# A change to a kernel

A Trainium2 kernel in raw Bass. Each change is traced through the code before it is run; then its result is given, and at the end why.

## The inputs

From the reference program:

~~~python
D_MODEL = 1024
BATCH = 1
SEQ = 1024
DEPTH = 1
CONV_WIDTH = 3
D_CONV = D_MODEL
CONV_GROUPS = 16
RET_HEADS = 4
RET_QK_DIM = D_MODEL // RET_HEADS
RET_V_DIM = 2 * D_MODEL // RET_HEADS
D_RET_QK = RET_HEADS * RET_QK_DIM
D_RET_V = RET_HEADS * RET_V_DIM
CHUNK = 128
ROPE_BASE = 10000.0
EPS = 1e-6
SPLITS = (D_CONV, D_CONV, D_CONV, D_CONV, D_RET_QK, D_RET_QK, D_RET_V, D_RET_V, D_MODEL, D_MODEL)
D_IN = sum(SPLITS)
kernel_name = "hybrid_shortconv_retention_gated_merge"
_drawn_inputs = setup_inputs
def setup_inputs(seed: int = 0) -> dict:
    key = jax.random.key(seed)
    ks = jax.random.split(key, 10)
    f32 = jnp.float32
    x = jax.random.normal(ks[0], (BATCH, SEQ, D_MODEL), f32)
    norm_g = 1.0 + 0.01 * jax.random.normal(ks[1], (DEPTH, D_MODEL), f32)
    w_in = jax.random.normal(ks[2], (DEPTH, D_MODEL, D_IN), f32) * D_MODEL ** -0.5
    conv_w = jax.random.normal(ks[3], (DEPTH, CONV_WIDTH, D_CONV), f32) * CONV_WIDTH ** -0.5
    conv_b = 0.01 * jax.random.normal(ks[4], (DEPTH, D_CONV), f32)
    w_a_out = jax.random.normal(ks[5], (DEPTH, D_CONV, D_MODEL), f32) * D_CONV ** -0.5
    w_b_out = jax.random.normal(ks[6], (DEPTH, D_RET_V, D_MODEL), f32) * D_RET_V ** -0.5
    w_o = jax.random.normal(ks[7], (DEPTH, D_MODEL, D_MODEL), f32) * D_MODEL ** -0.5
    final_g = 1.0 + 0.01 * jax.random.normal(ks[8], (D_MODEL,), f32)
    return {"x": x, "norm_g": norm_g, "w_in": w_in, "conv_w": conv_w, "conv_b": conv_b,
            "w_a_out": w_a_out, "w_b_out": w_b_out, "w_o": w_o, "final_g": final_g}
def setup_inputs(seed=0):
    import zlib
    import numpy as np
    out = dict(_drawn_inputs(seed))
    spreads = {}
    factors = {'norm_g': 6.154, 'conv_b': 200.0, 'final_g': 200.0, 'w_b_out': 8.0}
    for name, (base, spread) in spreads.items():
        noise = np.random.default_rng([zlib.crc32(name.encode()), seed]).standard_normal(out[name].shape)
        drawn = base * np.exp(spread * noise) if base else spread * noise
        out[name] = __import__('jax').numpy.asarray(drawn.astype(out[name].dtype))
    for name, factor in factors.items():
        out[name] = (out[name] * factor).astype(out[name].dtype)
    return out
~~~

## The kernel

This version passes the check below. Parts that the changes do not touch are left out, as marked.

~~~python
from contextlib import ExitStack
import numpy as np
import concourse.bass as bass
from concourse import mybir
F32 = mybir.dt.float32
F32R = mybir.dt.float32r
BF16 = mybir.dt.bfloat16
ACT = mybir.ActivationFunctionType
ALU = mybir.AluOpType
P = 128
D = 1024
T = 1024
KT = D // P
TT = T // P
HALF = 512
HEADS = 4
QK = D // HEADS
# ... lines 18 to 20 left out
EPS = 1e-6
CONV = 3
# ... lines 23 to 29 stand in the diff
GROUPS = 20
# ... lines 31 to 39 stand in the diff
CONS_AT = WORK_AT + 20 * KB
TP_AT = (CONS_AT + 18 * KB, CONS_AT + 34 * KB)
# ... lines 42 to 47 stand in the diff
    return VALUE_UNITS + 7 * g + ORDER.index(product)
def before(order, product):
    earlier = [q for q in order[:order.index(product)] if (q in IN_X) == (product in IN_X)]
    return earlier[-1] if earlier else None
def sums_until(order, product):
    return len([q for q in order[:order.index(product) + 1] if q not in (1, 2)])
# ... lines 54 to 67 left out
AHEAD = 4
SILU_TILES = (44, 45, 46)
CONV_OUT, RET_OUT, OUTPUT = range(3)
# ... lines 71 to 74 left out
LAST_ORDERS = ((1, 2, 6, 5, 7, 3, 4), (1, 2, 6, 5, 7, 3, 4), ORDER)
IN_FIRST = (1, 6, 7, 4)
LAST_STARTS = ((1, 2, 6, 5), (1, 2, 6, 5), STARTS)
AT = (dict(a=(95,), oa=(99,), s=(95,), t=(99,), c=(32,), oc=(36,), e=(47,), oe=(51,), b=(55,), ob=(79,), od=(83,), d=(36,)),
# ... lines 79 to 111 left out
    order = LAST_ORDERS[group]
# ... lines 113 to 129 left out
    return rope, table.astype(np.float32), np.eye(P, dtype=np.float32)
def build(nc, x_t, columns, w_value, w_channel, w_last, x_rows, final_g, rope, tables, identity, out):
# ... lines 132 to 139 left out
    def sb(name, at, shape, dt=F32):
        return nc.alloc_sbuf_tensor_at(name, shape, dt, offset=at)
    def sem(name):
        return held.enter_context(nc.semaphore(name))
    ident = sb("ident", BASE, [P, P])
    ones = sb("ones", BASE + 512, [P, P])
    cols = sb("cols", BASE + 1024, [P, KT * (2 + CONV)])
    small = sb("small", BASE + 1184, [P, 64])
    rms_var, rms_scale, minus_half, eps = (small[:, n * TT:(n + 1) * TT] for n in range(4))
    psum = held.enter_context(nc.psum_tensor("psum", [P, 8, BANK], F32))
    slots = sb("slots", SLOTS_AT, [P, SLOTS, 2, 1024], F32R)
    hc = sb("hc", HC_AT, [P, 7, 2, 4, HALF], F32R)
    v_d, v_b, v_a, v_c = (sb(f"value_{r}", WORK_AT + n * 8 * KB, [P, 2, 1024]) for n, r in enumerate("dbac"))
    value_work = {"a": v_a, "b": v_b, "c": v_c, "d": v_d}
    value_first, value_v, value_v2, value_c11 = (
# ... lines 155 to 159 left out
    u_pad = sb("u_pad", CONS_AT, [P, T + CONV - 1])
    gate_z = sb("gate_z", CONS_AT + 4608, [P, T])
    taps = sb("taps", CONS_AT + 4608 + 4 * KB, [P, T])
    rope_sb = sb("rope_sb", CONS_AT, [P, 2, T])
# ... lines 164 to 179 stand in the diff
    o_rows = sb("o_rows", HC_AT + 27 * KB, [P, 2, V])
    scored = sb("scored", HC_AT + 31 * KB, [P, 2, P])
    v_parts = sb("v_parts", HC_AT + 32 * KB, [P, 2, 2, V], F32R)
    keys = sb("keys", HC_AT + 40 * KB, [P, 2, 2, QK], F32R)
# ... lines 184 to 188 left out
    last_slots = [sb(f"last_slot{n}", SLOTS_AT + t * 2 * KB, [P, 2, 2, HALF], F32R) for n, t in enumerate(SLOT_TILES)]
    unused_last = sb("unused_last", SLOTS_AT + UNUSED_TILE * 2 * KB, [P, 2 * HALF], BF16)
    square_sum, o_var, o_scale = (small[:, 44 + 4 * n:48 + 4 * n] for n in range(3))
    late_sum = small[:, 56:60]
# ... lines 193 to 201 stand in the diff
    summed = sem("summed")
    w_hi, w_ready, unit_done = sem("w_hi"), sem("w_ready"), sem("unit_done")
    value_kept, value_c11_kept, value_sum = sem("value_kept"), sem("value_c11_kept"), sem("value_sum")
    value_out = {r: sem(f"value_out_{r}") for r in ("c11", "c22", "c21", "c12")}
    first_kept, c11_read, sum_made = sem("first_kept"), sem("c11_read"), sem("sum_made")
    gate_sig, tp_out = sem("gate_sig"), [sem(f"tp_out{n}") for n in range(2)]
    z_sig, z_made, conv_step, y_made, y_out = (sem(n) for n in ("z_sig", "z_made", "conv_step", "y_made", "y_out"))
# ... lines 209 to 214 stand in the diff
    decayed, score_hi, key_hi, key_ready, score_ready = (
        sem(n) for n in ("decayed", "score_hi", "key_hi", "key_ready", "score_ready"))
    v_hi, v_ready = sem("v_hi"), sem("v_ready")
    state_new, state_hi, state_ready = sem("state_new"), sem("state_hi"), sem("state_ready")
    o_squared, o_var_made, o_scaled, o_kept, o_gated = (
        sem(n) for n in ("o_squared", "o_var_made", "o_scaled", "o_kept", "o_gated"))
# ... lines 221 to 232 left out
        sem(n) for n in ("early_summed", "last_summed", "last_hi", "last_ready", "last_done"))
# ... lines 234 to 236 left out
        sem(n) for n in ("final_in", "row_squared", "row_var", "row_scaled", "row_ready", "row_out"))
    def g_col(k):
        return cols[:, k:k + 1]
    def flat(a):
        return a.rearrange("p a b -> p (a b)")
    def banks(first, count=2):
# ... lines 243 to 254 stand in the diff
        one, two = min(one, two), max(one, two)
        return arena[:, one:two + 1:two - one, :]
# ... lines 257 to 261 left out
    def last_banks(group, product, i):
        at = last_bank(group, product) + 2 * i
        return psum[:, at:at + 2, :]
    def o_place(s):
        at, chunk = o_tile(s), s // HEADS % 4
# ... lines 267 to 271 left out
    def _(sp):
# ... lines 273 to 276 left out
        def load_value(vg, role, quadrant, i):
            sp.dma_start(value_work[role][:, i, :], w_value[vg, quadrant, i]).then_inc(value_in[role][i], 16)
        def store_value(vg, which, source, half):
            head = 2 * vg + (which[1] == "2")
            sp.dma_start(value_d[head, 4 * half:4 * half + 4].rearrange("n p e -> p n e"), source[:, :, :])\
# ... lines 282 to 319 stand in the diff
        a22_again(1)
# ... lines 321 to 327 stand in the diff
        load_work(0, "c", 1)
        for which, source_of, after, half in (("c22", value_v2, 7, 1), ("c12", value_first, 3, 1), ("c21", value_v, 4, 0)):
            sp.wait_ge(value_sum, 10 + 2 * sums_until(ORDER, after))
# ... lines 331 to 335 left out
        def gate_stores(g):
            n, m = GATES_B.stop if g >= QZS.stop else 0, g % 2
            count = 3 * (g - (QZS.stop - n if n else 0))
# ... lines 339 to 522 left out
        for role in ("oa", "ob"):
# ... lines 524 to 551 left out
    def _(pool):
        pool.memset(ones[:, :], 1.0).then_inc(ones_made, 1)
        pool.memset(minus_half, -0.5).then_inc(ones_made, 1)
        pool.memset(eps, EPS).then_inc(ones_made, 1)
# ... lines 556 to 562 stand in the diff
        def value_s1(vg):
            for i in range(2):
                loaded(vg, "b", i)
                loaded(vg, "d", i)
                nc.gpsimd.tensor_tensor(v_d[:, i, :], v_b[:, i, :], v_d[:, i, :], ALU.add).then_inc(summed, 1)
        def value_s3(vg):
            for i in range(2):
                loaded(vg, "a", i)
                nc.gpsimd.tensor_tensor(v_b[:, i, :], v_a[:, i, :], v_b[:, i, :], ALU.subtract).then_inc(summed, 1)
        def value_s2(vg):
            for i in range(2):
                pool.wait_ge(w_ready, unit_of(vg, 1, i) + 1)
                pool.wait_ge(summed, 8 * vg + i + 1)
                nc.gpsimd.tensor_tensor(v_a[:, i, :], v_d[:, i, :], v_a[:, i, :], ALU.subtract).then_inc(summed, 1)
        def value_s4(vg):
            for i in range(2):
                loaded(vg, "c", i)
# ... lines 580 to 585 stand in the diff
        def buffers(g):
            return [work[ROLES[g][r]][:, :] for r in "abcde"]
# ... lines 588 to 613 left out
        def conv_gate(g, j):
# ... lines 615 to 620 left out
            elif j == 1:
                pool.wait_ge(c11_read, g + 1)
                pool.wait_ge(sum_made, 5 * g + sums_until(ORDER, 4))
                nc.gpsimd.tensor_tensor(early, early, tp_v[m][:, 1, :], ALU.mult).then_inc(z_made, 1)
# ... lines 625 to 641 stand in the diff
        value_s4(1)
        s1(0)
# ... lines 644 to 688 left out
        def quarter(group, role, c=0):
            return tiles(AT[group][role][c], 4)
        def difference(group, dst, left, right, i):
            nc.gpsimd.tensor_tensor(part(group, dst, i), part(group, left, i), part(group, right, i), ALU.subtract)\
                .then_inc(early_summed, 1)
# ... lines 694 to 762 left out
    def _(act):
        def high(u):
            if u >= SLOTS:
                act.wait_ge(unit_done, u - SLOTS + 1)
# ... lines 767 to 779 stand in the diff
                role = {1: "a", 6: "a", 2: "c", 5: "e", 7: "b", 3: "a", 4: "d"}[product]
                if product in (1, 2, 4):
                    act.wait_ge(work_in[ROLES[g][role]], 16 * LOADED[g + 1][ROLES[g][role]])
                else:
# ... lines 784 to 823 stand in the diff
            act.wait_ge(unit_done, unit_at(g, 1) + 1)
            if g == 0:
                act.wait_ge(value_out["c12"], 32)
# ... lines 827 to 834 left out
        def c11(g):
# ... lines 836 to 987 left out
        def retention_begins():
            act.wait_ge(table_in, 16)
            act.wait_ge(unit_done, unit_at(GROUPS - 1, 2) + 1)
            v_high(0)
            score_high(0)
# ... lines 993 to 1029 stand in the diff
                value_c11_out(1)
            if u < VALUE_UNITS:
# ... lines 1032 to 1115 left out
    def _(dve):
        def low(u):
            dve.wait_ge(w_hi, u + 1)
# ... lines 1119 to 1187 stand in the diff
            dve.wait_ge(unit_done, unit_at(g, product) + 1)
            one, v, v2 = (flat(a[m][:, :, :]) for a in (tp_first, tp_v, tp_v2))
# ... lines 1190 to 1195 left out
            dst, src = {6: (v, one), 5: (v2, one), 7: (v2, v2), 3: (one, one), 4: (v, v)}[product]
# ... lines 1197 to 1306 left out
        def last_low(u):
# ... lines 1308 to 1310 left out
            nc.vector.tensor_tensor(slot[:, 1, :, :], pair_at(group, product, j), slot[:, 0, :, :].bitcast(F32),
                                    ALU.subtract).then_inc(last_ready, 1)
        def retention_begins():
# ... lines 1314 to 1378 stand in the diff
            if g == CONVS.start and p == 0:
                dve.wait_ge(w_ready, VALUE_UNITS)
                nc.vector.memset(u_pad[:, 0:CONV - 1], 0.0).then_inc(conv_step, 1)
            if 0 < g <= GROUPS:
                last = g - 1
# ... lines 1384 to 1482 left out
        def difference(group, dst, left, right, i, op=ALU.subtract):
            nc.vector.tensor_tensor(part(group, dst, i), part(group, left, i), part(group, right, i), op)\
                .then_inc(last_summed, 1)
# ... lines 1486 to 1606 left out
    def _(pe):
        def value_unit(u):
# ... lines 1609 to 1638 stand in the diff
            last.then_inc(unit_done, 1)
        def unit(g, product):
# ... lines 1641 to 1647 stand in the diff
            elif prior == 2:
                pe.wait_ge(c11_read, g + 1)
# ... lines 1650 to 1660 left out
            for q in range(2):
                bank = psum[:, set_at(g, product) + q, :]
                for j in range(4):
                    w = slice((4 * q + j) * P, (4 * q + j + 1) * P)
                    x_high, x_low = (hc[:, KEPT_AT[product], part, j, :] for part in range(2))
                    nc.tensor.matmul(bank, slot[:, 0, w], x_high, start=product in STARTS and j == 0, stop=False,
                                     skip_group_check=True)
# ... lines 1668 to 1685 stand in the diff
            if s >= 2:
                if s - 2 < UPDATES:
# ... lines 1688 to 1690 left out
            for d in range(2):
                q_high, q_low, k_high, k_low = (8 * b + n + d for n in (0, 2, 4, 6))
                start, stop = d == 0, d == 1
                if s < UPDATES:
                    both = bank[:, 0:d + 2:d + 1, :]
# ... lines 1696 to 1734 left out
        def transposed(s):
# ... lines 1736 to 1738 left out
            for e in range(ET):
                last = nc.tensor.transpose(psum[:, s % 2, e * P:(e + 1) * P], o_rows[:, s % 2, e * P:(e + 1) * P],
# ... lines 1741 to 1744 left out
            pe.wait_ge(sum_made, 5 * (GROUPS - 1))
            scores(0)
# ... lines 1747 to 1761 stand in the diff
                if g == GROUPS - 1 and product == 4:
# ... lines 1763 to 1820 left out
    for vg in range(VALUE_GROUPS):
# ... lines 1822 to 1875 left out
~~~

## The check

Each version is built for the chip and then run in the instruction-level simulator with its race detector on. The run must end, and the outputs must be finite and agree with the reference within bounds. A version can fail by a data race, a semaphore race, a deadlock, NaN or inf, wrong values, a read of memory that it has not written, or a refusal by the build. The simulator fills memory that was never written with NaN and refuses most reads of bytes that still belong to an earlier tile.

## Change 1, to the kernel above

~~~diff
--- before.py
+++ after.py
@@ -23,7 +23,7 @@
 BANK = 512
 KB = 1024
 ORDER = (1, 6, 2, 5, 7, 3, 4)
-FIRST_ORDER = (1, 2, 6, 7, 5, 4, 3)
+FIRST_ORDER = (1, 2, 7, 3, 6, 4, 5)
 IN_X = (1, 2, 7, 4)
 STARTS = (1, 6, 7)
 VALUE_GROUPS, VALUE_UNITS = 2, 28
@@ -31,9 +31,12 @@
 GATES_B, CONVS, QZS = range(0, 2), range(2, 10), range(10, 18)
 UNITS = VALUE_UNITS + 7 * GROUPS
 SLOTS = 3
-WARM_UP = 12
-MADE = (1, 2, 6, 7, 5, 3, 4)
-KEPT_AT = {1: 0, 6: 1, 2: 2, 5: 3, 7: 4, 3: 5, 4: 6}
+WARM_UP = 15
+KEPT_AT = {1: 1, 6: 0, 2: 2, 5: 3, 7: 4, 3: 5, 4: 6}
+RAW_AT = {1: 0, 2: 6, 7: 3, 3: 4}
+MADE = ("raw", 6, 4, 5, 1, 7, 2, 3)
+ROW_TILES = (4, 5, 6, 7, 0, 1, 2, 3)
+ROW_SLOTS = 3
 BASE = 16512
 SLOTS_AT = BASE + 1856
 WORK_AT = SLOTS_AT + SLOTS * 8 * KB
@@ -42,6 +45,8 @@
 HC_AT = CONS_AT + 50 * KB
 def order_of(vg):
     return ORDER if vg else FIRST_ORDER
+def first_bank(product):
+    return 4 if product in (1, 7, 6, 5) else 0
 def unit_of(vg, product, half):
     return 14 * vg + 2 * order_of(vg).index(product) + half
 def unit_at(g, product):
@@ -164,16 +169,19 @@
     turn_a, turn_b = ([sb(f"turn_{r}{n}", CONS_AT + (8 + 4 * n + 2 * m) * KB, [P, HALF]) for n in range(2)]
                       for m, r in enumerate("ab"))
     silu_sig = sb("silu_sig", CONS_AT + 16 * KB, [P, HALF])
-    raw_b11 = sb("raw_b11", HC_AT + 5 * 16 * KB, [P, 4, HALF])
-    raw_b12 = sb("raw_b12", HC_AT + 5 * 16 * KB + 8 * KB, [P, 4, HALF])
-    raw_b22 = sb("raw_b22", HC_AT + 6 * 16 * KB, [P, 4, HALF])
-    raw_t2 = sb("raw_t2", HC_AT + 6 * 16 * KB + 8 * KB, [P, 4, HALF])
-    raw_b21 = sb("raw_b21", TP_AT[0] + 16 * KB, [P, 4, HALF])
-    squares = sb("squares", TP_AT[0], [P, 2, 1024])
-    added = sb("added", TP_AT[0] + 8 * KB, [P, 1024])
-    diagonal = sb("diagonal", TP_AT[0] + 12 * KB, [P, TT, P])
+    def raw(name, area, low):
+        return sb(name, HC_AT + area * 16 * KB + low * 8 * KB, [P, 4, HALF])
+    raw_b12, raw_b11 = raw("raw_b12", 1, 0), raw("raw_b11", 1, 1)
+    raw_t3, raw_b21 = raw("raw_t3", 2, 0), raw("raw_b21", 2, 1)
+    raw_t2, raw_b22 = raw("raw_t2", 5, 0), raw("raw_b22", 5, 1)
+    first_s3 = sb("first_s3", HC_AT + 5 * 16 * KB, [P, 2, 1024])
     quadrants = (raw_b11, raw_b21, raw_b12, raw_b22)
-    source = {1: raw_b11, 2: raw_b21, 6: raw_t2, 7: raw_b12, 5: raw_b11, 3: raw_b22, 4: raw_b21}
+    source = {"raw": raw_t3, 6: raw_t2, 4: raw_t2, 5: raw_b12, 1: raw_b11, 7: raw_t3, 2: raw_b21, 3: raw_b22}
+    rows_of_x = [sb(f"rows_of_x{n}", TP_AT[0] + (8 + 4 * n) * KB, [P, D]) for n in range(ROW_SLOTS)]
+    unused_square = sb("unused_square", TP_AT[0] + 20 * KB, [P, D], BF16)
+    diagonal = sb("diagonal", CONS_AT + 12 * KB, [P, 4, P])
+    factors = sb("factors", CONS_AT + 14 * KB, [P, 2, HALF])
+    token_sum = small[:, 32:32 + TT]
     qk = sb("qk", HC_AT, [P, 8 * AHEAD + 1, P], F32R)
     v_raw = sb("v_raw", HC_AT + 33 * 512, [P, AHEAD, V])
     table = sb("table", HC_AT + 49 * 512, [P, HEADS, P + 4])
@@ -193,9 +201,10 @@
     consts_in = sem("consts_in")
     ones_made = sem("ones_made")
     x_in = [sem(f"x_in{n}") for n in range(8)]
-    squared, square_added, sums_full = sem("squared"), sem("square_added"), sem("sums_full")
-    var_made, rms_made, diag_made, factors_full = sem("var_made"), sem("rms_made"), sem("diag_made"), sem("factors_full")
-    h_made, t1_made, t_made = sem("h_made"), sem("t1_made"), sem("t_made")
+    squared, var_made, rms_made, diag_made = (sem(n) for n in ("squared", "var_made", "rms_made", "diag_made"))
+    factors_full, factors_kept = sem("factors_full"), sem("factors_kept")
+    b12_scaled, h_made, t_made = sem("b12_scaled"), sem("h_made"), sem("t_made")
+    kept_scaled, kept_added = sem("kept_scaled"), sem("kept_added")
     h_hi, h_ready = sem("h_hi"), sem("h_ready")
     value_in = {r: [sem(f"value_in_{r}{n}") for n in range(2)] for r in "abcd"}
     work_in = [sem(f"work_in{n}") for n in range(5)]
@@ -209,6 +218,10 @@
     rope_in, turn_step, turn_hi, turn_lo, turn_out = (
         sem(n) for n in ("rope_in", "turn_step", "turn_hi", "turn_lo", "turn_out"))
     silu_sig_made, silu_made = sem("silu_sig_made"), sem("silu_made")
+    def value_source(vg, product):
+        if vg == 0 and product in (7, 3):
+            return first_s3 if product == 7 else v_c
+        return value_work[{1: "a", 6: "a", 2: "c", 5: "d", 7: "b", 3: "a", 4: "c"}[product]]
     qk_in, v_raw_in = ([sem(f"{n}{b}") for b in range(AHEAD)] for n in ("qk_in", "v_raw_in"))
     table_in, beside_q = sem("table_in"), sem("beside_q")
     score_full, rows_full, update_full, o_full = (sem(n) for n in ("score_full", "rows_full", "update_full", "o_full"))
@@ -243,12 +256,15 @@
         return psum[:, first:first + count, :].rearrange("p b n -> p (b n)")
     def halved(a, i):
         return flat(a[:, 2 * i:2 * i + 2, :])
-    def kept(product, part, i):
-        return flat(hc[:, KEPT_AT[product], part, 2 * i:2 * i + 2, :])
+    def raw_kept(product, part, j):
+        return hc[:, RAW_AT[product], part, j, :]
+    def half_kept(name, part, i):
+        area = RAW_AT[7] if name == "raw" else KEPT_AT[name]
+        return flat(hc[:, area, part, 2 * i:2 * i + 2, :])
     def set_at(g, product):
         return 4 * ((g + 1) % 2) + (0 if product in IN_X else 2)
-    def made(product, count=2):
-        return 2 * MADE.index(product) + count
+    def made(name, count=2):
+        return 12 + 2 * MADE.index(name) + count
     def tiles(first, count=2):
         return arena[:, first:first + count, :]
     def pair_of(one, two):
@@ -282,38 +298,45 @@
                 .then_inc(value_out[which], 16)
         sp.dma_start(cols[:, :], columns).then_inc(consts_in, 16)
         sp.dma_start(ident[:, :], identity).then_inc(consts_in, 16)
-        for q in range(2):
+        for q, role, quadrant in ((0, "a", 0), (1, "c", 1)):
             for i in range(2):
                 load_x(q, i)
-        for role, quadrant in (("a", 0), ("b", 2), ("d", 3)):
-            for i in range(2):
                 load_value(0, role, quadrant, i)
         for q in range(2, 4):
             for i in range(2):
                 load_x(q, i)
-        for i in range(2):
-            load_value(0, "c", 1, i)
+        for role, quadrant in (("b", 2), ("d", 3)):
+            for i in range(2):
+                load_value(0, role, quadrant, i)
+        for n, t in enumerate(ROW_TILES):
+            if n < ROW_SLOTS:
+                sp.wait_ge(h_hi, 2 * n + 2)
+            else:
+                sp.wait_ge(squared, n - ROW_SLOTS + 1)
+            sp.dma_start(rows_of_x[n % ROW_SLOTS][:, :], x_rows[t]).then_inc(x_in[n % ROW_SLOTS], 16)
         def a22_again(vg):
             for i in range(2):
                 sp.wait_ge(w_ready, unit_of(vg, 2, i) + 1)
                 sp.wait_ge(summed, 8 * vg + 6 + i + 1)
                 load_value(vg, "c", 3, i)
-        a22_again(0)
-        sp.wait_ge(value_c11_kept, 2)
+        sp.wait_ge(summed, 6)
+        for i in range(2):
+            load_value(1, "b", 2, i)
+        for i in range(2):
+            sp.wait_ge(w_ready, unit_of(0, 3, i) + 1)
+            load_value(0, "c", 3, i)
+        sp.wait_ge(kept_scaled, 12)
         store_value(0, "c11", value_c11, 0)
-        for role, quadrant, used in (("b", 2, 7), ("d", 3, 5), ("c", 1, 4)):
+        for role, quadrant, used in (("a", 0, 6), ("c", 1, 4), ("d", 3, 5)):
             for i in range(2):
                 sp.wait_ge(w_ready, unit_of(0, used, i) + 1)
                 load_value(1, role, quadrant, i)
-        sp.wait_ge(value_sum, 2 * sums_until(FIRST_ORDER, 5))
+        sp.wait_ge(value_sum, 6)
+        store_value(0, "c21", value_v, 0)
+        sp.wait_ge(value_sum, 8)
         store_value(0, "c22", value_v2, 1)
-        for i in range(2):
-            sp.wait_ge(w_ready, unit_of(0, 3, i) + 1)
-            load_value(1, "a", 0, i)
-        sp.wait_ge(value_sum, 2 * sums_until(FIRST_ORDER, 4))
-        store_value(0, "c21", value_v, 0)
-        sp.wait_ge(value_sum, 2 * sums_until(FIRST_ORDER, 3))
-        store_value(0, "c12", value_first, 1)
+        sp.wait_ge(value_sum, 10)
+        store_value(0, "c12", value_c11, 1)
         def load_work(g, role, quadrant):
             n = ROLES[g][role]
             sp.dma_start(work[n][:, :], w_channel[g, quadrant]).then_inc(work_in[n], 16)
@@ -321,7 +344,7 @@
         sp.wait_ge(w_ready, unit_of(1, 5, 1) + 1)
         load_work(0, "a", 0)
         load_work(0, "b", 2)
-        sp.wait_ge(value_c11_kept, 4)
+        sp.wait_ge(value_c11_kept, 2)
         store_value(1, "c11", value_c11, 0)
         sp.wait_ge(w_ready, unit_of(1, 7, 1) + 1)
         load_work(0, "d", 3)
@@ -556,7 +579,9 @@
         def factor(half):
             t = slice(4 * half, 4 * half + 4)
             pool.wait_ge(ones_made, 3)
-            pool.wait_ge(var_made, half + 1)
+            pool.wait_ge(squared, 4 if half else 8)
+            nc.gpsimd.tensor_scalar(rms_var[:, t], token_sum[:, t], 1.0 / D, EPS, ALU.mult, ALU.add).then_inc(var_made, 1)
+            pool.wait_ge(var_made, 1 if half else 2)
             nc.gpsimd.tensor_tensor(rms_scale[:, t], rms_var[:, t], minus_half[:, t], ALU.pow).then_inc(rms_made, 1)
         def loaded(vg, role, i, again=0):
             pool.wait_ge(value_in[role][i], 16 * ((2 * vg if role == "c" else vg) + again + 1))
@@ -580,6 +605,24 @@
                 pool.wait_ge(w_ready, unit_of(vg, 6, i) + 1)
                 pool.wait_ge(summed, 8 * vg + 4 + i + 1)
                 nc.gpsimd.tensor_tensor(v_a[:, i, :], v_c[:, i, :], v_a[:, i, :], ALU.subtract).then_inc(summed, 1)
+        def first_s3_made(i):
+            loaded(0, "a", i)
+            loaded(0, "b", i)
+            nc.gpsimd.tensor_tensor(first_s3[:, i, :], v_a[:, i, :], v_b[:, i, :], ALU.subtract).then_inc(summed, 1)
+        def first_s1(i):
+            loaded(0, "d", i)
+            nc.gpsimd.tensor_tensor(v_d[:, i, :], v_b[:, i, :], v_d[:, i, :], ALU.add).then_inc(summed, 1)
+        def first_s2(i):
+            pool.wait_ge(w_ready, unit_of(0, 1, i) + 1)
+            pool.wait_ge(summed, 3 + 3 * i)
+            nc.gpsimd.tensor_tensor(v_a[:, i, :], v_d[:, i, :], v_a[:, i, :], ALU.subtract).then_inc(summed, 1)
+        def first_s4(i):
+            pool.wait_ge(w_ready, unit_of(0, 2, i) + 1)
+            pool.wait_ge(summed, 4 + 3 * i)
+            nc.gpsimd.tensor_tensor(v_c[:, i, :], v_c[:, i, :], v_a[:, i, :], ALU.subtract).then_inc(summed, 1)
+        def add_first(to, count):
+            pool.wait_ge(kept_scaled, count)
+            pool.dma_start(to[:, :, :], value_first[:, :, :], accum_op=ALU.add).then_inc(kept_added, 16)
         def work_loaded(g, role):
             n = ROLES[g][role]
             pool.wait_ge(work_in[n], 16 * LOADED[g + 1][n])
@@ -625,17 +668,18 @@
             else:
                 pool.wait_ge(z_made, 3 * c + 2)
                 nc.gpsimd.tensor_tensor(late, late, tp_v2[m][:, 1, :], ALU.mult).then_inc(z_made, 1)
+        for i in range(2):
+            first_s3_made(i)
+        factor(1)
+        first_s1(0)
+        first_s2(0)
+        first_s4(0)
+        first_s1(1)
         factor(0)
-        value_s1(0)
-        value_s3(0)
-        value_s2(0)
-        factor(1)
-        pool.wait_ge(h_made, 3 * 4)
-        pool.wait_ge(h_ready, made(1))
-        for i in range(2):
-            nc.gpsimd.tensor_tensor(halved(raw_b11, i), halved(raw_b12, i), halved(raw_b11, i), ALU.subtract)\
-                .then_inc(t1_made, 1)
-        value_s4(0)
+        first_s2(1)
+        first_s4(1)
+        add_first(value_v2, 12)
+        add_first(value_c11, 16)
         value_s1(1)
         value_s3(1)
         value_s2(1)
@@ -767,13 +811,15 @@
             if u < VALUE_UNITS:
                 vg, n = divmod(u, 14)
                 product, i = order_of(vg)[n // 2], n % 2
-                role = {1: "a", 6: "a", 2: "c", 5: "d", 7: "b", 3: "a", 4: "c"}[product]
                 if product in (1, 2, 4):
+                    role = {1: "a", 2: "c", 4: "c"}[product]
                     loads = (2 * vg if role == "c" else vg) + (product == 4)
                     act.wait_ge(value_in[role][i], 16 * (loads + 1))
+                elif vg:
+                    act.wait_ge(summed, 8 + 2 * (5, 7, 6, 3).index(product) + i + 1)
                 else:
-                    act.wait_ge(summed, 8 * vg + 2 * (5, 7, 6, 3).index(product) + i + 1)
-                src = value_work[role][:, i, :]
+                    act.wait_ge(summed, {7: 1 + i, 5: 3 + 3 * i, 6: 4 + 3 * i, 3: 5 + 3 * i}[product])
+                src = value_source(vg, product)[:, i, :]
             else:
                 g, n = divmod(u - VALUE_UNITS, 7)
                 product = ORDER[n]
@@ -784,40 +830,57 @@
                     act.wait_ge(summed, 16 + 4 * g + (5, 7, 6, 3).index(product) + 1)
                 src = work[ROLES[g][role]][:, :]
             nc.scalar.activation(slots[:, u % SLOTS, 0, :], src, ACT.Copy).then_inc(w_hi, 1)
-        def square(half, m):
-            n = 4 * half + m
-            act.wait_ge(x_in[n], 16)
-            if m >= 2:
-                act.wait_ge(square_added, 3 * half + 1 + (m - 2))
-            elif half:
-                act.wait_ge(square_added, 3)
-            nc.scalar.activation(squares[:, m % 2, :], halved(quadrants[2 * half + m // 2], m % 2), ACT.Square)\
-                .then_inc(squared, 1)
-        def h_high(product, i):
-            if product in (1, 2):
-                act.wait_ge(h_made, 4 * (product - 1) + 2 * i + 2)
-            elif product == 5:
-                act.wait_ge(t1_made, i + 1)
-            elif product == 3:
-                act.wait_ge(h_made, 16)
-                act.wait_ge(h_ready, made(5))
-            else:
-                act.wait_ge(t_made, 2 * (6, 7, 4).index(product) + i + 1)
-                if product == 4:
-                    act.wait_ge(h_ready, made(3))
-            nc.scalar.activation(kept(product, 0, i), halved(source[product], i), ACT.Copy).then_inc(h_hi, 1)
+        def raw_high(product, i):
+            q = {1: 0, 2: 1, 3: 3}[product]
+            act.wait_ge(x_in[2 * q + i], 16)
+            for j in range(2 * i, 2 * i + 2):
+                nc.scalar.activation(raw_kept(product, 0, j), quadrants[q][:, j, :], ACT.Copy, scale=g_col(4 * (q % 2) + j))\
+                    .then_inc(h_hi, 1)
+        def b12_times_g(i):
+            act.wait_ge(x_in[4 + i], 16)
+            for j in range(2 * i, 2 * i + 2):
+                nc.scalar.activation(raw_b12[:, j, :], raw_b12[:, j, :], ACT.Copy, scale=g_col(j)).then_inc(b12_scaled, 1)
+        def square(n):
+            t = ROW_TILES[n]
+            act.wait_ge(x_in[n % ROW_SLOTS], 16 * (n // ROW_SLOTS + 2))
+            if n:
+                act.wait_ge(squared, n)
+            nc.scalar.activation(unused_square[:, :], rows_of_x[n % ROW_SLOTS][:, :], ACT.Square,
+                                 accum_out=token_sum[:, t:t + 1]).then_inc(squared, 1)
+        def keep_factors(half):
+            act.wait_ge(factors_full, 1 if half else 2)
+            nc.scalar.activation(factors[:, half, :], psum[:, 3 - half, :], ACT.Copy).then_inc(factors_kept, 1)
+        def scale_rows(a):
+            act.wait_ge(rms_made, 2)
+            act.wait_ge(value_sum, 2)
+            for t in range(4):
+                nc.scalar.activation(a[:, t, :], a[:, t, :], ACT.Copy, scale=rms_scale[:, t:t + 1]).then_inc(kept_scaled, 1)
+        def keep_scaled(product, to):
+            act.wait_ge(unit_done, unit_of(0, product, 1) + 1)
+            act.wait_ge(rms_made, 1)
+            for t in range(4):
+                nc.scalar.activation(to[:, t, :], psum[:, first_bank(product) + t, :], ACT.Copy,
+                                     scale=rms_scale[:, 4 + t:5 + t]).then_inc(kept_scaled, 1)
+        def h_high(name, i):
+            if name == "raw":
+                act.wait_ge(t_made, 2 * i + 2)
+            elif name in (6, 4, 5, 7):
+                act.wait_ge(t_made, {7: 4, 6: 6, 4: 8, 5: 10}[name] + i + 1)
+                act.wait_ge(unit_done, unit_of(0, {6: 1, 4: 2, 5: 7, 7: 3}[name], 1) + 1)
+            else:
+                act.wait_ge(h_made, {1: 4, 2: 8, 3: 12}[name])
+                act.wait_ge(h_ready, made({1: 5, 2: 7, 3: 4}[name]))
+            nc.scalar.activation(half_kept(name, 0, i), halved(source[name], i), ACT.Copy).then_inc(h_hi, 1)
         def value_first_kept(vg):
             act.wait_ge(unit_done, unit_of(vg, 1, 1) + 1)
             if vg:
-                act.wait_ge(value_out["c12"], 16)
-            else:
-                act.wait_ge(square_added, 6)
+                act.wait_ge(kept_added, 32)
             for i in range(2):
-                nc.scalar.activation(halved(value_first, i), banks(2 * i), ACT.Copy).then_inc(value_kept, 1)
+                nc.scalar.activation(halved(value_first, i), banks((0 if vg else 4) + 2 * i), ACT.Copy)\
+                    .then_inc(value_kept, 1)
         def value_c11_out(vg):
             act.wait_ge(unit_done, unit_of(vg, 2, 1) + 1)
-            if vg:
-                act.wait_ge(value_out["c11"], 16)
+            act.wait_ge(value_out["c12"], 16)
             for i in range(2):
                 nc.scalar.activation(halved(value_c11, i), banks(2 * i), ACT.Copy).then_inc(value_c11_kept, 1)
         def first(g):
@@ -993,37 +1056,52 @@
         act.wait_ge(consts_in, 32)
         act.wait_ge(ones_made, 3)
         nc.scalar.activation(small[:, 40:41], eps[:, 0:1], ACT.Copy)
-        for m in range(4):
-            square(0, m)
-        high(0)
-        high(1)
-        h_high(1, 0)
-        h_high(1, 1)
-        square(1, 0)
-        square(1, 1)
-        h_high(2, 0)
-        h_high(2, 1)
-        square(1, 2)
-        square(1, 3)
+        for i in range(2):
+            raw_high(1, i)
+            high(i)
+        raw_high(2, 0)
         high(2)
+        raw_high(2, 1)
+        for i in range(2):
+            b12_times_g(i)
+        for i in range(2):
+            raw_high(3, i)
         high(3)
+        for i in range(2):
+            h_high("raw", i)
         value_first_kept(0)
+        high(4)
+        for n in range(3):
+            square(n)
+        high(5)
+        for n in range(3, 6):
+            square(n)
+        high(6)
+        for n in range(6, TT):
+            square(n)
+        keep_factors(1)
+        high(7)
+        keep_factors(0)
+        keep_scaled(7, value_v2)
         for i in range(2):
             h_high(6, i)
-            high(4 + i)
-        value_c11_out(0)
-        for product in (7, 5):
-            for i in range(2):
-                h_high(product, i)
-        for u in range(4, UNITS + 5):
-            if u + 2 < UNITS and u + 2 >= 6:
+            high(8 + i)
+        scale_rows(value_first)
+        scale_rows(value_c11)
+        high(10)
+        for i in range(2):
+            h_high(4, i)
+        act.wait_ge(value_out["c11"], 16)
+        keep_scaled(3, value_c11)
+        high(11)
+        for i in range(2):
+            h_high(5, i)
+        for u in range(10, UNITS + 5):
+            if u + 2 < UNITS:
                 high(u + 2)
-            if u == 5:
-                h_high(3, 0)
-                h_high(3, 1)
-            if u == 6:
-                h_high(4, 0)
-                h_high(4, 1)
+            if u in (11, 12, 13, 14):
+                for i in range(2):
+                    h_high({11: 1, 12: 7, 13: 2, 14: 3}[u], i)
             if u == unit_of(1, 1, 1) + 1:
                 value_first_kept(1)
             if u == unit_of(1, 2, 1) + 1:
@@ -1119,69 +1197,88 @@
             if u < VALUE_UNITS:
                 vg, n = divmod(u, 14)
                 product, i = order_of(vg)[n // 2], n % 2
-                src = value_work[{1: "a", 6: "a", 2: "c", 5: "d", 7: "b", 3: "a", 4: "c"}[product]][:, i, :]
+                src = value_source(vg, product)[:, i, :]
             else:
                 g, n = divmod(u - VALUE_UNITS, 7)
                 src = work[ROLES[g][{1: "a", 6: "a", 2: "c", 5: "e", 7: "b", 3: "a", 4: "d"}[ORDER[n]]]][:, :]
             slot = slots[:, u % SLOTS]
             nc.vector.tensor_tensor(slot[:, 1, :], src, slot[:, 0, :].bitcast(F32), ALU.subtract).then_inc(w_ready, 1)
-        def add_square(half, m):
-            dve.wait_ge(squared, 4 * half + m + 1)
-            if m == 1:
-                if half:
-                    dve.wait_ge(sums_full, 1)
-                nc.vector.tensor_tensor(added[:, :], squares[:, 0, :], squares[:, 1, :], ALU.add).then_inc(square_added, 1)
-            else:
-                dve.wait_ge(square_added, 3 * half + m - 1)
-                nc.vector.tensor_tensor(added[:, :], added[:, :], squares[:, m % 2, :], ALU.add).then_inc(square_added, 1)
-        def variance(half):
-            t = slice(4 * half, 4 * half + 4)
-            dve.wait_ge(sums_full, half + 1)
-            nc.vector.tensor_scalar(rms_var[:, t], psum[:, 5, t], 1.0 / D, EPS, ALU.mult, ALU.add).then_inc(var_made, 1)
         def diagonals(half):
-            dve.wait_ge(rms_made, half + 1)
+            dve.wait_ge(rms_made, 1 if half else 2)
             dve.wait_ge(consts_in, 32)
-            for t in range(4 * half, 4 * half + 4):
-                nc.vector.tensor_scalar(diagonal[:, t, :], ident[:, :], rms_scale[:, t:t + 1], None, ALU.mult)\
+            if half == 0:
+                dve.wait_ge(factors_full, 1)
+            for n in range(4):
+                t = 4 * half + n
+                nc.vector.tensor_scalar(diagonal[:, n, :], ident[:, :], rms_scale[:, t:t + 1], None, ALU.mult)\
                     .then_inc(diag_made, 1)
-        def scaled(q, i):
-            dve.wait_ge(factors_full, q // 2 + 1)
-            dve.wait_ge(x_in[2 * q + i], 16)
-            dve.wait_ge(squared, 4 * (q // 2) + 2 * (q % 2) + i + 1)
+        def raw_low(product, i):
+            q, at = {1: 0, 2: 1, 3: 3}[product], {1: 0, 2: 4, 3: 8}[product]
             for j in range(2 * i, 2 * i + 2):
+                dve.wait_ge(h_hi, at + j + 1)
+                nc.vector.scalar_tensor_tensor(raw_kept(product, 1, j), quadrants[q][:, j, :], g_col(4 * (q % 2) + j),
+                                               raw_kept(product, 0, j).bitcast(F32), ALU.mult, ALU.subtract)\
+                    .then_inc(h_ready, 1)
+        def t3_without_factors(j):
+            dve.wait_ge(b12_scaled, j + 1)
+            dve.wait_ge(x_in[6 + j // 2], 16)
+            nc.vector.scalar_tensor_tensor(raw_t3[:, j, :], raw_b22[:, j, :], g_col(4 + j), raw_b12[:, j, :],
+                                           ALU.mult, ALU.subtract).then_inc(t_made, 1)
+        def scaled(q):
+            half = q // 2
+            dve.wait_ge(factors_kept, 1 if half else 2)
+            for j in range(4):
                 at = quadrants[q][:, j, :]
-                nc.vector.scalar_tensor_tensor(at, at, g_col(4 * (q % 2) + j), psum[:, 6 + q // 2, :],
-                                               ALU.mult, ALU.mult).then_inc(h_made, 1)
-        def h_low(product, i):
-            dve.wait_ge(h_hi, made(product, i + 1))
-            nc.vector.tensor_tensor(kept(product, 1, i), halved(source[product], i), kept(product, 0, i).bitcast(F32),
+                nc.vector.scalar_tensor_tensor(at, at, g_col(4 * (q % 2) + j), factors[:, half, :], ALU.mult, ALU.mult)\
+                    .then_inc(h_made, 1)
+        def times_factors(a, count_on, i):
+            dve.wait_ge(factors_kept, 1)
+            both = a[:, 2 * i:2 * i + 2, :]
+            f = factors[:, 1:2, :].broadcast_to([P, 2, HALF])
+            nc.vector.tensor_tensor(both, both, f, ALU.mult).then_inc(count_on, 1)
+        def h_low(name, i):
+            dve.wait_ge(h_hi, made(name, i + 1))
+            nc.vector.tensor_tensor(half_kept(name, 1, i), halved(source[name], i), half_kept(name, 0, i).bitcast(F32),
                                     ALU.subtract).then_inc(h_ready, 1)
-        def difference(dst, left, right, i):
-            nc.vector.tensor_tensor(halved(dst, i), halved(left, i), halved(right, i), ALU.subtract).then_inc(t_made, 1)
-        def value_add(vg, product):
-            order = order_of(vg)
-            dve.wait_ge(unit_done, unit_of(vg, product, 1) + 1)
-            done = 10 * vg + 2 * sums_until(order, product)
+        def combined(dst, left, right, i, op=ALU.subtract):
+            nc.vector.tensor_tensor(halved(dst, i), halved(left, i), halved(right, i), op).then_inc(t_made, 1)
+        def first_add(product):
+            dve.wait_ge(unit_done, unit_of(0, product, 1) + 1)
+            dst, src = {2: (value_c11, value_first), 6: (value_v, value_v2), 4: (value_v, value_v),
+                        5: (value_v2, value_v2)}[product]
+            if product == 2:
+                dve.wait_ge(value_kept, 2)
+            if product == 6:
+                dve.wait_ge(kept_added, 16)
+                dve.wait_ge(squared, TT)
+            if product == 4:
+                dve.wait_ge(value_sum, 4)
+            for i in range(2):
+                nc.vector.tensor_tensor(halved(dst, i), banks(first_bank(product) + 2 * i), halved(src, i), ALU.add)\
+                    .then_inc(value_sum, 1)
+            if product == 5:
+                dve.wait_ge(kept_added, 32)
+                for i in range(2):
+                    nc.vector.tensor_tensor(halved(value_c11, i), banks(first_bank(5) + 2 * i), halved(value_c11, i),
+                                            ALU.add).then_inc(value_sum, 1)
+        def value_add(product):
+            dve.wait_ge(unit_done, unit_of(1, product, 1) + 1)
+            done = 10 + 2 * sums_until(ORDER, product)
             at = 0 if product in IN_X else 4
-            earlier, later = sorted((5, 7), key=order.index)
             for i in range(2):
-                if product == 6 or product == earlier:
-                    dve.wait_ge(value_kept, 2 * vg + i + 1)
+                if product in (6, 5):
+                    dve.wait_ge(value_kept, 2 + i + 1)
                     dst, src = (value_v if product == 6 else value_v2), value_first
-                    if vg and i == 0:
+                    if i == 0:
                         dve.wait_ge(value_out["c21" if product == 6 else "c22"], 16)
-                    if vg == 0 and product == 6:
-                        dve.wait_ge(factors_full, 2)
-                    if vg == 0 and product == earlier:
-                        dve.wait_ge(h_ready, made(4))
-                elif product == later:
+                elif product == 7:
                     dve.wait_ge(value_sum, done - 2 - 1 + i)
                     dst = src = value_v2
                 elif product == 3:
                     dst = src = value_first
                 else:
                     dst = src = value_v
-                    dve.wait_ge(value_sum, 10 * vg + i + 1)
+                    dve.wait_ge(value_sum, 10 + i + 1)
                 nc.vector.tensor_tensor(halved(dst, i), banks(at + 2 * i), halved(src, i), ALU.add).then_inc(value_sum, 1)
         def add(g, product):
             m, at = g % 2, banks(set_at(g, product))
@@ -1314,65 +1411,77 @@
             score_decayed(0)
             key_low(0)
             score_low(0)
-        for m in range(1, 4):
-            add_square(0, m)
-        variance(0)
-        low(0)
-        low(1)
+        for i in range(2):
+            raw_low(1, i)
+            low(i)
+        raw_low(2, 0)
+        low(2)
+        raw_low(2, 1)
+        for j in range(4):
+            t3_without_factors(j)
+        for i in range(2):
+            raw_low(3, i)
+        low(3)
+        for i in range(2):
+            h_low("raw", i)
+        low(4)
+        low(5)
+        diagonals(1)
+        first_add(2)
+        low(6)
+        dve.wait_ge(h_ready, made("raw"))
+        for i in range(2):
+            times_factors(raw_t3, t_made, i)
+        low(7)
         diagonals(0)
-        for i in range(2):
-            scaled(0, i)
-            h_low(1, i)
-        for i in range(2):
-            scaled(1, i)
-        add_square(1, 1)
-        for i in range(2):
-            h_low(2, i)
-        add_square(1, 2)
-        add_square(1, 3)
-        low(2)
-        variance(1)
-        low(3)
-        diagonals(1)
-        for q in (2, 3):
-            for i in range(2):
-                scaled(q, i)
-        dve.wait_ge(h_made, 16)
-        for i in range(2):
-            dve.wait_ge(t1_made, i + 1)
-            difference(raw_t2, raw_b22, raw_b11, i)
+        scaled(0)
+        dve.wait_ge(h_made, 4)
+        dve.wait_ge(t_made, 6)
+        dve.wait_ge(w_ready, unit_of(0, 7, 1) + 1)
+        for i in range(2):
+            combined(raw_t2, raw_t3, raw_b11, i, ALU.add)
         for i in range(2):
             h_low(6, i)
-            low(4 + i)
-        dve.wait_ge(t1_made, 2)
-        for i in range(2):
-            difference(raw_b12, raw_b22, raw_b12, i)
-        for product in (7, 5):
-            for i in range(2):
-                h_low(product, i)
-        for u in range(4, UNITS + 5):
-            if 4 <= u <= VALUE_UNITS:
-                vg, n = divmod(u - 1, 14)
-                product = order_of(vg)[n // 2]
-                if n % 2 and product not in (1, 2):
-                    value_add(vg, product)
+            low(8 + i)
+        scaled(1)
+        dve.wait_ge(h_made, 8)
+        dve.wait_ge(h_ready, made(6))
+        for i in range(2):
+            combined(raw_t2, raw_b21, raw_t2, i)
+        low(10)
+        for i in range(2):
+            h_low(4, i)
+        for i in range(2):
+            times_factors(raw_b12, b12_scaled, i)
+        dve.wait_ge(b12_scaled, 6)
+        for i in range(2):
+            combined(raw_b12, raw_b12, raw_b11, i)
+        low(11)
+        for i in range(2):
+            h_low(5, i)
+        first_add(6)
+        for u in range(10, UNITS + 5):
+            if u == 12:
+                first_add(4)
+            if u == 14:
+                first_add(5)
+            if 14 < u <= VALUE_UNITS:
+                n = u - 15
+                if n % 2 and ORDER[n // 2] not in (1, 2):
+                    value_add(ORDER[n // 2])
             if u == UNITS:
                 retention_begins()
             if VALUE_UNITS < u <= UNITS:
                 g, n = divmod(u - 1 - VALUE_UNITS, 7)
                 if ORDER[n] not in (1, 2):
                     add(g, ORDER[n])
-            if 6 <= u + 2 < UNITS:
+            if u + 2 < UNITS:
                 low(u + 2)
-            if u == 5:
-                h_low(3, 0)
-                h_low(3, 1)
-                dve.wait_ge(h_ready, made(2))
-                difference(raw_b21, raw_b21, raw_t2, 0)
-                difference(raw_b21, raw_b21, raw_t2, 1)
-            if u == 6:
-                h_low(4, 0)
-                h_low(4, 1)
+            if u == 10:
+                scaled(3)
+            if u in (12, 13, 14, 15):
+                for i in range(2):
+                    h_low({12: 1, 13: 7, 14: 2, 15: 3}[u], i)
             if u < VALUE_UNITS:
                 continue
             g, p = divmod(u - VALUE_UNITS, 7)
@@ -1609,30 +1718,48 @@
             vg, n = divmod(u, 14)
             order = order_of(vg)
             product, i = order[n // 2], n % 2
-            at = 0 if product in IN_X else 4
             pe.wait_ge(w_ready, u + 1)
-            if vg == 0:
-                pe.wait_ge(h_ready, made(product, i + 1))
-            prior = before(order, product)
-            if i == 0:
-                if prior == 2:
-                    pe.wait_ge(value_c11_kept, 2 * vg + 2)
-                elif prior is not None and prior != 1:
-                    pe.wait_ge(value_sum, 10 * vg + 2 * sums_until(order, prior))
-                elif prior is None and vg:
-                    pe.wait_ge(value_sum, 2 * sums_until(FIRST_ORDER, 4 if product == 1 else 3))
-                elif product == 6:
-                    pe.wait_ge(h_made, 16)
+            if vg == 0 and product in (1, 2, 3):
+                pe.wait_ge(h_ready, {1: 0, 2: 4, 3: 8}[product] + 2 * i + 2)
+            else:
+                pe.wait_ge(h_ready, made("raw" if vg == 0 and product == 7 else product, i + 1))
+            area = RAW_AT[product] if vg == 0 and product in RAW_AT else KEPT_AT[product]
+            if vg:
+                at, prior = 0 if product in IN_X else 4, before(order, product)
+                starts = STARTS
+                if i == 0:
+                    if prior == 2:
+                        pe.wait_ge(value_c11_kept, 2)
+                    elif prior == 1:
+                        pass
+                    elif prior is not None:
+                        pe.wait_ge(value_sum, 10 + 2 * sums_until(order, prior))
+                    else:
+                        pe.wait_ge(value_sum, 6 if product == 1 else 10)
+            else:
+                at, prior = first_bank(product), None
+                starts = (1, 2, 7, 3, 6, 4)
+                if i == 0:
+                    if product == 7:
+                        pe.wait_ge(value_kept, 2)
+                    elif product == 3:
+                        pe.wait_ge(value_sum, 2)
+                    elif product in (6, 4):
+                        pe.wait_ge(kept_scaled, 4 if product == 6 else 16)
+                    elif product == 5:
+                        pe.wait_ge(value_sum, 4)
             slot = slots[:, u % SLOTS]
             for kk in range(2):
                 w_high, w_low = (slot[:, part, kk * HALF:(kk + 1) * HALF] for part in range(2))
                 for t in range(4):
                     if prior == 1 and i == 0 and kk == 0 and t % 2 == 0:
                         pe.wait_ge(value_kept, 2 * vg + t // 2 + 1)
+                    if vg == 0 and product == 3 and i == 0 and kk == 0 and t >= 2:
+                        pe.wait_ge(factors_kept, t - 1)
                     rows = slice(t * P, (t + 1) * P)
-                    x_high, x_low = (hc[:, KEPT_AT[product], part, 2 * i + kk, rows] for part in range(2))
+                    x_high, x_low = (hc[:, area, part, 2 * i + kk, rows] for part in range(2))
                     bank = psum[:, at + t, :]
-                    nc.tensor.matmul(bank, x_high, w_high, start=product in STARTS and i == 0 and kk == 0, stop=False,
+                    nc.tensor.matmul(bank, x_high, w_high, start=product in starts and i == 0 and kk == 0, stop=False,
                                      skip_group_check=True)
                     nc.tensor.matmul(bank, x_high, w_low, start=False, stop=False, skip_group_check=True)
                     last = nc.tensor.matmul(bank, x_low, w_high, start=False, stop=i == 1 and kk == 1, skip_group_check=True)
@@ -1641,7 +1768,7 @@
             u = unit_at(g, product)
             pe.wait_ge(w_ready, u + 1)
             if g == 0:
-                pe.wait_ge(h_ready, 14)
+                pe.wait_ge(h_ready, made(3))
             prior = before(ORDER, product)
             if prior == 1:
                 pe.wait_ge(first_kept, g + 1)
@@ -1668,18 +1795,11 @@
                     nc.tensor.matmul(bank, slot[:, 0, w], x_low, start=False, stop=False, skip_group_check=True)
                     last = nc.tensor.matmul(bank, slot[:, 1, w], x_high, start=False, stop=j == 3, skip_group_check=True)
             last.then_inc(unit_done, 1)
-        def token_sums(half):
-            pe.wait_ge(square_added, 3 * half + 3)
-            for t in range(4):
-                for i in range(2):
-                    last = nc.tensor.matmul(psum[:, 5, 4 * half + t:4 * half + t + 1],
-                                            added[:, i * HALF + t * P:i * HALF + (t + 1) * P], ones[:, 0:1],
-                                            start=i == 0, stop=i == 1)
-            last.then_inc(sums_full, 1)
         def spread_factors(half):
-            pe.wait_ge(diag_made, 4 * half + 4)
-            nc.tensor.matmul(psum[:, 6 + half, :], ones[:, :],
-                             flat(diagonal[:, 4 * half:4 * half + 4, :]), start=True, stop=True).then_inc(factors_full, 1)
+            pe.wait_ge(diag_made, 4 if half else 8)
+            pe.wait_ge(value_sum, 2)
+            nc.tensor.matmul(psum[:, 3 - half, :], ones[:, :], flat(diagonal[:, :, :]), start=True, stop=True)\
+                .then_inc(factors_full, 1)
         def scores(s):
             b, bank = s % AHEAD, psum[:, 4 + s % 2, :].rearrange("p (a c) -> p a c", c=P)
             pe.wait_ge(qk_in[b], 16 * (s // AHEAD + 1))
@@ -1747,15 +1867,9 @@
         pe.wait_ge(ones_made, 3)
         for n in range(WARM_UP):
             nc.tensor.matmul(psum[:, 4, 0:P], ones[:, :], ones[:, :], start=True, stop=True)
-        token_sums(0)
-        spread_factors(0)
-        value_unit(0)
-        value_unit(1)
-        value_unit(2)
-        token_sums(1)
-        value_unit(3)
-        spread_factors(1)
-        for u in range(4, VALUE_UNITS):
+        for u in range(VALUE_UNITS):
+            if u in (5, 6):
+                spread_factors(6 - u)
             value_unit(u)
         for g in range(GROUPS):
             for product in ORDER:
~~~

### Trace

1. Hunks in diff order.
 - FIRST_ORDER becomes (1,2,7,3,6,4,5); KEPT_AT, RAW_AT, MADE and `first_bank` are new.
 - Raw quadrants move into `hc` areas 1, 2 and 5. `first_s3`, `rows_of_x`, `unused_square`, `diagonal` and `factors` are placed, and `token_sum` is small[:,32:40].
 - Semaphores `b12_scaled`, `factors_kept`, `kept_scaled` and `kept_added` are added; `value_source`, `half_kept` and `made` are rewritten.
 - SP gets new load and store order and row loads reusing `x_in[0..2]`.
 - Pool gets `factor`, `first_s*` and `add_first`, which issues accumulating DMAs.
 - ACT gets raw splits, squares with an accumulator, and scaling during PSUM evacuation.
 - DVE gets `first_add` and a vg=1-only `value_add`. PE gets new banks, waits and `spread_factors`.

2. Units of vg 0: product 1 = 0,1; 2 = 2,3; 7 = 4,5; 3 = 6,7; 6 = 8,9; 4 = 10,11; 5 = 12,13. `summed` on Pool: s3 gives 1,2; s1(0) 3; s2(0) 4; s4(0) 5; s1(1) 6; s2(1) 7; s4(1) 8. ACT waits 7: 1+i, 5: 3/6, 6: 4/7, 3: 5/8. These agree.

3. Kept copies. `made` gives raw 14, 6→16, 4→18, 5→20, 1→22, 7→24, 2→26, 3→28. ACT issues raw splits (12), raw, 6, 4, 5, then 1, 7, 2, 3 at u=11..14; DVE follows the same order. Area 0 is rewritten for 6 after unit_done 2, area 6 for 4 after 4, area 3 for 5 after 6, area 4 for 7 after 8. Area 1 holds raw_b12/raw_b11: `h_high(1)` overwrites b12 only after h_ready 20, and the low part is made in place over b11. Area 2 waits for made(7). Area 5 is taken last, after b22 is scaled (h_made 12). `first_s3` shares raw_t2's bytes; the writer waits w_ready 6, by which both halves were split. No overlap remains open.

4. Arithmetic. t3 = b22−b12 is unscaled and product 7 is multiplied by rms_scale[4+t] on leaving PSUM. t2 = t3·f+b11, t4 = b21−t2, t1 = b12−b11. `t_made` runs 4, 6, 8, 10, 12, against waits 6+i+1, 8+i+1 and 10+i+1. Banks 4-7 hold 1, 7, 6, then 6+5, since 5 is not in `starts`. c11 = M1+M2; v2 = M7+M1; v = M6+v2, then +M4; v2 += M6+M5; value_c11 = M3+M1+(M6+M5). These are the four quadrants, so the formulas hold.

5. PSUM. `spread_factors(1)` writes bank 2 before unit 5 and `spread_factors(0)` bank 3 before unit 6, both after value_sum 2. Unit 6 at t=2 waits factors_kept 1, at t=3 waits 2. Product 7 waits value_kept 2, 6 waits kept_scaled 4, 4 waits kept_scaled 16, 5 waits value_sum 4. vg 1 waits value_sum 6 and 10. The Trainium skill makes the bank × quadrant the unit to guard; these waits do so.

6. Rows of x. The old waits suggest that rows_of_x may share bytes with the value results, whose placement lines are left out. If so, does `keep_scaled(7, value_v2)` follow the squares? `keep_factors(0)` needs factors_full 2, hence diag_made 8, rms_made 2, squared 8. `first_add(6)` waits squared 8 itself. Row load n reuses x_in[n%3] only after h_hi 2n+2, or after squared n−2, so the previous count was already consumed; ACT waits 32, 48, 64. Closed.

7. Deadlock trial. ACT high(6) needs unit_done 4; diagonals(1) needs squared 4, already issued by then. high(7) follows keep_factors(1), which needs PE before unit 5; unit 4 can run. `keep_scaled(3)` waits value_out["c11"] 16, whose store waits kept_scaled 12, issued earlier on ACT; the SP waits before it are summed 6 and w_ready 7 and 8, all reachable. high(10) needs the second c load, behind those same waits. high(14) needs the load of a after w_ready 9 and 10. At u=14 first_add(5) needs unit_done 14, and low(16) comes afterwards. value_s1(1) needs d loaded after w_ready 14. No cycle appears.

8. The accumulating DMAs. Pool runs `add_first(value_v2, 12)` then `add_first(value_c11, 16)`, each with `.then_inc(kept_added, 16)`. Between them stands only `pool.wait_ge(kept_scaled, 16)`. Does that imply that the first DMA has landed? kept_scaled 13..16 come from `keep_scaled(3, value_c11)`, which waits unit_done 8, rms_made 1 and value_out["c11"] 16. None of these depends on kept_added. The two DMAs can therefore be in flight together.

9. The consumer is `dve.wait_ge(kept_added, 16)` in `first_add(6)`, guarding the read of value_v2. The Trainium skill's DMA page says up to 16 engines finish independently, each posting +1, and that with two DMAs in flight on one semaphore the lower count can be met by the later one's early increments. For example, 12 from the first and 4 from the second give 16 while value_v2 is still partly unadded. Does another wait in `first_add(6)` close it? unit_done 10 needs kept_scaled 4; squared 8 says nothing about the add. Neither closes it. The waits for 32 (`first_add(5)`, `value_first_kept(1)`) need both DMAs and are sound.

10. Other shared counters: b12_scaled takes four ACT and then two DVE increments, with b12_scaled ordered by `t3_without_factors` before DVE adds its own; value_sum and t_made are DVE-only. value_out["c12"] second use follows a wait for 16. Nothing else is loose.

11. Weighing: buffers, banks and formulas close in the printed lines. The kept_added wait for 16 is the single unordered one, met by increments of two DMAs. If the checker treats one Pool queue's DMAs as ordered, the run would pass; otherwise the forecast is a semaphore race there.

Verdict before the run: it fails with a semaphore race (chance of passing: 42 in 100).

### Result

The version failed with a semaphore race.

~~~text
SemaphoreRace: DVE (I-3758) waits for semaphore $120 kept_added >= 16, which can be met by Pool (I-900) (incremented it to 16) and also by Pool (I-902) (incremented it to 32): on hardware the wait may pass after either.
~~~

## Trying a fix

Steps 8 and 9 found it: I-3758 is the wait for 16 in `first_add(6)`, and I-900 and I-902 are the two `add_first` DMAs counting on $120 `kept_added`. The second must be issued only after the first has landed, so Pool needs a wait between the calls.

~~~diff
--- before.py
+++ after.py
@@ -680,4 +680,5 @@
         first_s4(1)
         add_first(value_v2, 12)
+        pool.wait_ge(kept_added, 16)
         add_first(value_c11, 16)
         value_s1(1)
~~~

The second DMA's increments now follow the first's full 16, so DVE's wait for 16 can be met only by the first, and both waits for 32 still see both. The first DMA needs only `kept_scaled` 12, which does not depend on Pool's later work, so the new wait closes no cycle. No buffer or count changes. What remains is a second fault that the first one hid, perhaps in left-out placements or in rounding of the new arithmetic. Chance of passing: 80 in 100.

The patched version passed the check.

The pass confirms that the added wait closes the race; the patched version was not run on a chip. It cures the fault: the second DMA's increments now follow the first's full count. "must be issued only after the first has landed" is too strong, since a semaphore for each DMA would also do. The patch gives up the overlap of the two DMAs. No other printed place shows the slip.

## Why change 1 failed

The rule, from the Trainium skill's DMA page: the engines of a DMA finish independently, so with two DMAs in flight on one semaphore the later one's early increments can fill the earlier one's count. That page reports stale reads of this kind on trn2, so a chip would be exposed to wrong values. Before the change no such DMA existed: `value_add` did these sums on DVE.

The trace in hindsight. The trace's forecast was right, and by the real cause, found in steps 8 and 9. Step 1 is false in "KEPT_AT, RAW_AT, MADE and `first_bank` are new": `KEPT_AT` and `MADE` stood before and get new values. It is also false in calling `value_source` and `half_kept` rewritten: `value_source` is new, and `half_kept` replaces `kept`. Step 7's list of the SP waits before the c11 store omits those of the row loads, `h_hi` up to 6 and `squared` up to 5; ACT issues what they need earlier, so its conclusion stands. Recounted, the numbers hold: `summed` 1 to 8, `made` 14 to 28, `t_made` 4 to 12, `kept_scaled` 4, 12, 16. Step 6 allowed for buffer placement in left-out lines but closed without it. The result settles step 11's doubt: the checker does not take the increments of these two DMAs of the Pool queue on `kept_added` as ordered. The patched version passed with one added wait on Pool, which supports the closures of steps 3 to 7 and 10 in the simulator.

To carry over. When a change gives two DMAs one semaphore and a consumer waits for the first's count, check that the second is issued only after something that depends on the first's full count; issue from the same queue does not supply that.
